# A change to a kernel

A Trainium2 kernel in raw Bass. Each change is traced through the code before it is run; then its result is given, and at the end why.

## The inputs

From the reference program:

~~~python
D_MODEL = 2048
BATCH = 1
SEQ = 256
DEPTH = 1
DA_HEADS = 4
DA_HD = 64
DA_W = DA_HEADS * 2 * DA_HD
SW_HEADS = 8
SW_KV = 2
SW_HD = 64
WINDOW = 128
SW_QW = SW_HEADS * SW_HD
SW_KW = SW_KV * SW_HD
MB_HEADS = 8
MB_HD = 64
MB_W = MB_HEADS * MB_HD
MB_BLOCK = 256
MB_TOPK = 3
MB_CHUNK = 32
Q_BLOCK = 128
N_BUCKETS = 32
MAX_DIST = 128
N_ATT_HEADS = DA_HEADS + SW_HEADS + MB_HEADS
N_BRANCH = 3
IN_W = 3 * DA_W + SW_QW + 2 * SW_KW + 3 * MB_W + N_BRANCH * D_MODEL
D_FF = 5632
CONV_W = 3
EPS = 1e-6
DEPTH_2 = 2
SB_HEADS = 8
SB_HEAD_DIM = 128
SB_WIDTH = SB_HEADS * SB_HEAD_DIM
POOL_WINDOWS = (2, 4, 8, 16)
POOL_GROUPS = len(POOL_WINDOWS)
POOL_WIDTH = D_MODEL - SB_WIDTH
POOL_GROUP_DIM = POOL_WIDTH // POOL_GROUPS
MIX_WIDTH = SB_WIDTH + POOL_WIDTH
EVEN_IN = 4 * SB_WIDTH + 2 * POOL_WIDTH
BLOCK_Q = 128
RWKV_HEAD_DIM = 64
RWKV_HEADS = D_MODEL // RWKV_HEAD_DIM
DECAY_LORA = 96
ICLR_LORA = 96
GN_EPS = 64e-5
L2_EPS = 1e-12
LN_EPS = 1e-5
N_EVEN = (DEPTH_2 + 1) // 2
def setup_inputs(seed=0):
    out = dict(first_inputs(seed))
    for name, value in second_inputs(seed + 1).items():
        if name != "x":
            out[name + "_2"] = value
    return out
def setup_inputs(seed=0):
    import zlib
    import numpy as np
    out = dict(_drawn_inputs(seed))
    spreads = {}
    factors = {'diff_subln_g': 3.129,
     'sinks': 5.254,
     'post_mix_g': 2.949,
     'pre_ffn_g': 3.091,
     'post_ffn_g': 4.315,
     'conv_b': 2.994,
     'od_w1_2': 8.0,
     'od_w2_2': 8.0,
     'od_a0_2': 7.562,
     'od_k_k_2': 23.03,
     'od_k_a_2': 4.981,
     'od_gn_w_2': 6.75,
     'od_gn_b_2': 25.304}
    for name, (base, spread) in spreads.items():
        noise = np.random.default_rng([zlib.crc32(name.encode()), seed]).standard_normal(out[name].shape)
        drawn = base * np.exp(spread * noise) if base else spread * noise
        out[name] = __import__('jax').numpy.asarray(drawn.astype(out[name].dtype))
    for name, factor in factors.items():
        out[name] = (out[name] * factor).astype(out[name].dtype)
    return out
~~~

## The kernel

This version passes the check below. Parts that the changes do not touch are left out, as marked.

~~~python
import math
from contextlib import ExitStack
import numpy as np
import concourse.bass as bass
from concourse import mybir
F32 = mybir.dt.float32
F32R = mybir.dt.float32r
ALU = mybir.AluOpType
ACT = mybir.ActivationFunctionType
AX = mybir.AxisListType
D = 2048
KT = D // 128
S = 256
# ... lines 14 to 77 left out
    at, out = 0, {}
# ... lines 79 to 85 left out
        self.weights = weights
# ... lines 87 to 92 left out
def build(nc, a, segments="ABCD"):
# ... lines 94 to 97 left out
    PH = 87
    def at(name, shape, dt, kb):
        return nc.alloc_sbuf_tensor_at(name, shape, dt, offset=BASE + int(kb * KB))
    semaphores = {}
    def sem(name):
        if name not in semaphores:
            semaphores[name] = ctx.enter_context(nc.semaphore(name))
        return semaphores[name]
# ... lines 106 to 115 left out
    ident = at("ident", [128, 128], F32, 80)
# ... lines 117 to 123 left out
    PS = [ctx.enter_context(nc.psum_tensor(f"bank{i}", [128, 512], F32)) for i in range(8)]
# ... lines 125 to 143 left out
    def load_weights(sp):
        for j in jobs:
            def one(p, g, c, wait=True, slot=0):
                w, k0, col, width = j.weights(p)
                if wait:
                    sp.wait_ge(sem("w_low_made"), g * 2 - 6)
# ... lines 150 to 152 left out
            if not j.looped:
                for p in range(j.panels):
                    for c in range(j.chunks):
                        if j.name == "odd_out" and p == 0 and c == 2:
                            group_loads(sp)
                            await_step(sp, "post_pool", "out", GROUPS - 1)
                        g = j.g0 + p * j.chunks + c
                        one(p, g, c, g >= 4, g % 4)
            else:
                first = 0
                if j.g0 == 0:
# ... lines 164 to 167 left out
                    first = 1
# ... lines 169 to 186 left out
    def split_units(eng, high, j, first, count, i=None):
# ... lines 188 to 220 left out
    def panel_products(pe, j, p_static, g, P, ready=None, each=None):
# ... lines 222 to 224 left out
        pe.wait_ge(sem("acc_free"), P + 1)
# ... lines 226 to 244 left out
    def evacuate(act, j, p_static, g_end, out, free=None, f=ACT.Copy):
# ... lines 246 to 251 left out
        act.activation(out(1), PS[2 * par + 1][:, 0:width], f).then_inc(sem("acc_free"), 1)
# ... lines 253 to 287 left out
    def run_vec(vec, j, post=None, each=None):
# ... lines 289 to 325 left out
    def turn_high(act, turn, out, scale=None):
        for n in range(turn.tiles // 2):
# ... lines 328 to 333 left out
            else:
                act.activation(out[:, 2 * n, :], bank[:, 0:256], ACT.Copy, scale=scale(2 * n))
                act.activation(out[:, 2 * n + 1, :], bank[:, 256:512], ACT.Copy,
                               scale=scale(2 * n + 1)).then_inc(sem("x_high_made"), 1)
    def turn_low(vec, turn, hi, lo, scale=None):
# ... lines 339 to 354 left out
    def turned_ready(pe, turn):
        def ready(c, k):
            if c is None:
                pe.wait_ge(sem("turned_read"), turn.first + turn.tiles // 2)
            elif k % 2 == 0:
                pe.wait_ge(sem("turned_read"), turn.first + 2 * c + k // 2 + 1)
# ... lines 361 to 372 left out
    def root_act(act, r):
        act.wait_ge(sem("mean_made"), r.first + 1)
        act.activation(stat[:, r.at], stat[:, r.at], ACT.Sqrt).then_inc(sem("root_made"), 1)
    def root_vec_2(vec, r):
        vec.wait_ge(sem("root_made"), r.first + 1)
        vec.reciprocal(stat[:, r.at], stat[:, r.at]).then_inc(sem("inverse_made"), 1)
        vec.wait_ge(sem("inverse_made"), r.first + 1)
# ... lines 380 to 392 left out
    def start_act(act):
        act.dma_start(X[:, :, :], XR).then_inc(sem("x_loaded"), 16)
        act.dma_start(ident[:, :], table("ident")).then_inc(sem("start_loaded"), 16)
# ... lines 396 to 412 left out
    def start_vec(vec):
        vec.memset(small[:, :], 0.0).then_inc(sem("acc_free"), 2)
# ... lines 415 to 475 left out
    def a_pool(gp):
# ... lines 477 to 487 left out
        for h in range(20):
            if h >= 4:
                gp.wait_ge(sem("scores"), last_use[h - 4] + 1)
# ... lines 491 to 507 left out
    def a_pe(pe):
# ... lines 509 to 514 left out
        def ft_ready(n):
            pe.wait_ge(sem("acc_free"), jq.p0 + jq.panels + 2)
# ... lines 517 to 519 left out
        for i in range(len(U) + 2):
            if i < len(U):
# ... lines 522 to 524 left out
                if i == 0:
                    pe.wait_ge(sem("turned_read"), TA_f.first + 11)
# ... lines 527 to 530 left out
                pe.matmul(bank[:, 0:128], FT[r, qt, 0:128], FT[r, kt, 0:128], start=False, stop=True,
                          skip_group_check=True)
                pe.matmul(bank[:, 128:384], FT[r, qt, 128:256], FT[r, kt, 0:256], start=False, stop=True,
                          skip_group_check=True).then_inc(sem("scores"), 1)
            if 1 <= i <= len(U):
# ... lines 536 to 539 left out
                for b in range(3):
                    tr = pe.transpose(PS[6 + n % 2][:, 128 * b:128 * b + 128], PR[n % 2][:, 128 * b:128 * b + 128],
                                      ident[:, :])
                tr.then_inc(sem("probs_transposed"), 1)
            if i >= 2:
# ... lines 545 to 552 left out
                pe.matmul(bank[:, 128:128 + w], pt[:, 256:384], PJ[:, 1, vc:vc + w], start=False, stop=True
                          ).then_inc(sem("values"), 1)
# ... lines 555 to 560 left out
        run_pe(pe, plan["branches"], lambda c, k: pe.wait_ge(sem("turned_read"), TA_y.first + 6) if k == 0 else None)
# ... lines 562 to 564 left out
    def a_act(act):
# ... lines 566 to 570 left out
        act.activation(small[:, 34:36], small[:, 32:34], ACT.Exp).then_inc(sem("lam_exps"), 1)
        run_act(act, plan["qkv"], lambda p, t: PJ[:, t, PANEL * p:PANEL * p + (PANEL if p < 7 else 256)])
        for i in range(len(U) + 1):
            if i < len(U):
# ... lines 575 to 578 left out
                if kind == "b":
                    s = h - 4
                    act.activation(small[:, 48 + 2 * s:50 + 2 * s], nstat[:, 2 * i:2 * i + 2], ACT.Exp,
                                   bias=sinks[:, s:s + 1])
                act.activation(PR[i % 2][:, 0:128], PS[4 + i % 2][:, 0:128], ACT.Exp,
                               bias=nstat[:, 2 * i:2 * i + 1], accum_out=small[:, 64 + 2 * i - 0:65 + 2 * i])
                act.activation(PR[i % 2][:, 128:384], PS[4 + i % 2][:, 128:384], ACT.Exp,
                               bias=nstat[:, 2 * i + 1:2 * i + 2], accum_out=small[:, 65 + 2 * i:66 + 2 * i]
                               ).then_inc(sem("probs"), 1)
            if i >= 1:
                n = i - 1
                act.wait_ge(sem("probs_transposed"), n + 1)
                if n >= 2:
                    act.wait_ge(sem("values"), n - 1)
# ... lines 593 to 614 left out
        square_sums(act, lambda t: YA[:, t, :], 10, JK,
                    lambda: act.wait_ge(sem("acc_free"), plan["mix_out"].p0 + 4 + 2))
# ... lines 617 to 622 left out
    def a_vec(vec):
# ... lines 624 to 635 left out
        vec.tensor_reduce(small[:, 32:34], lamv[:, 0:3:2, :], AX.X, ALU.add).then_inc(sem("lam_sums"), 1)
# ... lines 637 to 639 left out
        vec.scalar_tensor_tensor(out=small[:, 37:38], in0=small[:, 35:36], scalar=-0.2, in1=small[:, 34:35],
                                 op0=ALU.add, op1=ALU.subtract).then_inc(sem("a_vec"), 1)
# ... lines 642 to 644 left out
        vec.wait_ge(sem("acc_free"), jq.p0 + jq.panels + 2)
        vec.tensor_copy(KS[:, :, 0:64], PJ[:, :, 2112:2176])
        vec.tensor_copy(KS[:, :, 64:128], PJ[:, :, 2048:2112]).then_inc(sem("k_swapped"), 1)
        for n in range(11):
            vec.wait_ge(sem("turned"), TA_f.first + n + 1)
            q = n in (0, 1, 4, 5, 7, 8)
            m = TA_f.first + n
# ... lines 652 to 654 left out
        for i in range(len(U) + 2):
            if i < len(U):
                kind, h, qt, half, kt, vc, w, oc = U[i]
                vec.wait_ge(sem("scores"), i + 1)
# ... lines 659 to 666 left out
            if i >= 2:
                n = i - 2
                kind, h, qt, half, kt, vc, w, oc = U[n]
                vec.wait_ge(sem("values"), n + 1)
                sm = small[:, 64 + 2 * n:66 + 2 * n]
                if kind == "b":
                    s = h - 4
                    vec.tensor_tensor(sm, sm, small[:, 48 + 2 * s:50 + 2 * s], ALU.add).then_inc(sem("a_vec"), 1)
# ... lines 675 to 684 left out
                for t in range(2):
# ... lines 686 to 688 left out
                    elif kind == "a":
                        op = vec.scalar_tensor_tensor(out=PJ[:, t, oc:oc + w], in0=src, scalar=r, in1=TM[:, t, :],
                                                      op0=ALU.mult, op1=ALU.add)
# ... lines 692 to 699 left out
        vec.tensor_tensor(ya, ya, stat[:, 2:10].rearrange("p (t h) -> p t h", t=2).unsqueeze(3).to_broadcast([128, 2, 4, 128]),
# ... lines 701 to 703 left out
        def bias(p):
            P = panel_number(jg, p)
            vec.wait_ge(sem("acc_free"), P + 3)
# ... lines 707 to 709 left out
            vec.tensor_tensor(g, g, BG[q][:, :].unsqueeze(1).to_broadcast([128, 2, PANEL]), ALU.add
                              ).then_inc(sem("gate_biased"), 1)
        run_vec(vec, jg, bias)
        jb = plan["branches"]
        def mix(p):
            n, b = p // 3, p % 3
            vec.wait_ge(sem("acc_free"), jb.p0 + p + 3)
# ... lines 717 to 720 left out
            else:
# ... lines 722 to 724 left out
                vec.tensor_tensor(m, m, BR[p % 2][:, :, :], ALU.add).then_inc(sem("mix_made"), 1)
# ... lines 726 to 733 left out
    def add_normed(vec, y, col, row, done):
# ... lines 735 to 737 left out
        for t in range(2):
            vec.wait_ge(sem(done), t + 1)
            vec.tensor_tensor(X[:, t, :], X[:, t, :], y[:, t, :], ALU.add).then_inc(sem(done), 1)
# ... lines 741 to 751 left out
    CW = at("b_taps", [128, 2, 4, 4], F32, 86.5)
# ... lines 753 to 771 left out
    def b_pe(pe):
# ... lines 773 to 775 left out
        def turn_up(i, q, first=False):
            pe.wait_ge(sem("acc_free"), i * 2 + (j.p0 + q + 3))
            for b in range(2):
                if not first:
                    pe.wait_ge(sem("convolved"), i * 4 + (2 * q + b - 3))
                bank = PS[4 + 2 * q + b]
                for k in range(2):
                    for t in range(2):
                        f = 2 * b + k
                        tr = pe.transpose(bank[:, 256 * k + 128 * t:256 * k + 128 * t + 128],
                                          UP[q][:, t, 128 * f:128 * f + 128], ident[:, :])
# ... lines 787 to 803 left out
    def b_act(act):
# ... lines 805 to 815 left out
        def last_tap(i, q):
            act.wait_ge(sem("taps_ready"), i * 2 + (q + 1))
            for b in range(2):
                act.wait_ge(sem("up_turned"), i * 4 + (2 * q + b + 1))
                for k in range(2):
                    f = 2 * b + k
                    op = act.activation(CV[q][:, f, :], PS[4 + 2 * q + b][:, 256 * k:256 * k + 256], ACT.Identity,
                                        scale=CW[:, q, 2, f:f + 1], bias=CW[:, q, 3, f:f + 1])
# ... lines 824 to 859 left out
        square_sums(act, lambda t: YB[:, t, :], 14, JB2, lambda: act.wait_ge(sem("acc_free"), jd.p0 + 4 + 2))
        root_act(act, RT_f)
    JB2 = at("b_squares_out", [128, 1, D], F32, PH + 24)
    def b_vec(vec):
# ... lines 864 to 871 left out
        def panel(i, q, first=0, count=4):
            at = q * 4 + first
# ... lines 874 to 880 left out
        def older_taps(i, q, between=None):
            for b in range(2):
# ... lines 883 to 885 left out
                for k in range(2):
                    f = 2 * b + k
                    for lag in (1, 2):
                        src = PS[4 + 2 * q + b][:, 256 * k:256 * k + 256 - lag]
                        c = CV[q][:, f, lag:256]
                        op = vec.scalar_tensor_tensor(out=c, in0=src, scalar=CW[:, q, 2 - lag, f:f + 1], in1=c,
                                                      op0=ALU.mult, op1=ALU.add)
# ... lines 893 to 934 left out
        vec.wait_ge(sem("ffn_gain_loaded"), 16)
        vec.wait_ge(sem("x_back"), 16)
        add_normed(vec, YB, 14, RB, "ffn_added")
    SQB = 4 if "A" in segments else 1
    ch = at("c_x_high", [128, KT, S], F32R, PH)
    cl = at("c_x_low", [128, KT, S], F32R, PH + 16)
    PC = at("c_proj", [128, 2, 6144], F32, PH + 32)
    FC = at("c_feature_rows", [128, 16, S], F32, PH + 80)
    SP = [at(f"c_softplus{i}", [128, 384], F32, PH + 96 + 1.5 * i) for i in range(2)]
    TC = [at(f"c_log{i}", [128, 384], F32, PH + 99 + 1.5 * i) for i in range(2)]
    WT = [at(f"c_weights{i}", [128, 384], F32, PH + 102 + 1.5 * i) for i in range(2)]
    pools = at("c_pool_tables", [128, 4, 384], F32, PH + 105)
    prow = at("c_pool_scale", [128, 1024], F32, PH + 111)
    suffix = at("c_suffix", [128, 128], F32, PH + 115)
    m_ones = at("c_minus_ones", [128, 128], F32, PH + 115.5)
    before = at("c_before", [128, 128], F32, PH + 116)
    hidden = at("c_hidden", [128, 128], F32, PH + 116.5)
    PL = at("c_pooled", [128, 8, S], F32, PH + 80)
    WP = at("c_pool_weights", [128, 2, 4, 256], F32, PH + 88)
    YC = at("c_out", [128, 2, D], F32, PH + 80)
    LN = at("c_norm_rows", [128, 2, D], F32, PH + 96)
    if "C" in segments:
        w_ev = kview(a["ev_w_in_2"][0])
        add_job("even_qkv", lambda p: (w_ev, 0, (p if isinstance(p, int) else p[0] * 2 + p[1]) * PANEL, PANEL),
                6, 4, lambda p, c: (ch, cl, 4 * c), 2)
        add_job("even_rest", lambda p: (w_ev, 0, (6 + p) * PANEL, PANEL), 6, 4, lambda p, c: (ch, cl, 4 * c), 0)
        w_eo = kview(a["ev_w_out_2"][0])
        add_job("even_out", lambda p: (w_eo, 0, PANEL * p, PANEL), 4, 4, lambda p, c: (ch, cl, 4 * c), 0)
        TC_x, TC_f, TC_m = Turn(16, True), Turn(16, False), Turn(16, True)
    def diagonal(x):
        return x[:, :].rearrange("p (b s) -> p b s", b=3)[:, 0:3:2, :]
    def c_ready(e):
        if "B" in segments:
            e.wait_ge(sem("ffn_added"), 4)
        else:
            e.wait_ge(sem("x_loaded"), 16)
    def c_pool(gp):
        c_ready(gp)
        for g in range(4):
            gp.dma_start(pools[:, g, 0:256], table(f"pool{g}a")).then_inc(sem("c_loaded"), 16)
            gp.dma_start(pools[:, g, 256:384], table(f"pool{g}b")).then_inc(sem("c_loaded"), 16)
        gp.dma_start(prow[:, :], a["ev_pool_scale_2"][0].partition_broadcast(128)).then_inc(sem("c_loaded"), 16)
        gp.dma_start(suffix[:, :], table("suffix")).then_inc(sem("c_loaded"), 16)
        gp.dma_start(m_ones[:, :], table("minus_ones")).then_inc(sem("c_loaded"), 16)
        gp.dma_start(before[:, :], table("before")).then_inc(sem("c_loaded"), 16)
        gp.dma_start(hidden[:, :], table("hidden")).then_inc(sem("c_loaded"), 16)
        gp.wait_ge(sem("stick_values"), 8)
        for g in range(4):
            gp.dma_start(WP[:, :, g, :], a["ev_w_pool_2"][0, g].rearrange("(k p) n -> p k n", p=128)
                         ).then_inc(sem("pool_weights_loaded"), 16)
        gp.wait_ge(sem("mixed_made"), 12)
# ... lines 986 to 991 stand in the diff
        def rows(n):
            if n == 0:
                pe.wait_ge(sem("acc_free"), plan["even_qkv"].p0 + 6 + 2)
            m = TC_f.first + n
            pe.wait_ge(sem("turned_read"), m - 3)
            for k in (2 * n, 2 * n + 1):
                for t in range(2):
# ... lines 999 to 1041 stand in the diff
                          start=(k == 0), stop=True, skip_group_check=True)
                mm = pe.matmul(bank[:, 256 * k + 128:256 * k + 256], PC[:, 1, c:c + 128], pools[:, g, 256:384],
# ... lines 1044 to 1050 stand in the diff
            for t in range(2):
                for k in range(2):
                    mm = pe.matmul(bank[:, 256 * t:256 * t + 256], PL[:, 2 * g + k, 128 * t:128 * t + 128],
                                   WP[:, k, g, :], start=(k == 0), stop=(k == 1))
            mm.then_inc(sem("pool_products"), 1)
        def each(c):
# ... lines 1057 to 1068 stand in the diff
                lambda n: pe.wait_ge(sem("mixed_made"), 8 if n < 4 else 5 + n))
        run_pe(pe, plan["even_out"], turned_ready(pe, TC_m))
# ... lines 1071 to 1096 stand in the diff
        run_act(act, plan["even_out"], lambda p, t: YC[:, t, PANEL * p:PANEL * p + PANEL])
        norm_act(act, 0)
    def c_vec(vec):
        turn_low(vec, TC_x, ch, cl)
        run_vec(vec, plan["even_qkv"])
        freed = plan["even_rest"].p0 + 2
        def rows(n):
            m = TC_f.first + n
            vec.wait_ge(sem("turned"), m + 1)
# ... lines 1106 to 1138 stand in the diff
            vec.wait_ge(sem("pool_scaled"), g + 1)
            vec.wait_ge(sem("acc_free"), freed + 5 + g // 2)
            vec.tensor_tensor(pool_out(g), pool_out(g), PC[:, :, 5120 + 256 * g:5120 + 256 * g + 256], ALU.mult
                              ).then_inc(sem("mixed_made"), 1)
        def each(c):
# ... lines 1144 to 1160 stand in the diff
    NORMS = {}
    def norm_act(act, n):
        n = n if "C" in segments else 0
        act.wait_ge(sem("variance_ready"), n + 1)
        act.activation(nstat[:, 94:96], nstat[:, 94:96], ACT.Sqrt).then_inc(sem("deviation_made"), 1)
    def norm_vec(vec, y, rows, loaded, job, done, n):
        n = n if "C" in segments else 0
        steps = [9 * n]
        def step(op):
            steps[0] += 1
            op.then_inc(sem("norm_step"), 1)
        def behind(k=0):
            vec.wait_ge(sem("norm_step"), steps[0] - k)
        vec.wait_ge(sem("acc_free"), job.p0 + job.panels + 2)
        for t in range(2):
            step(vec.scalar_tensor_tensor(out=X[:, t, :], in0=X[:, t, :], scalar=ALPHA, in1=y[:, t, :],
                                          op0=ALU.mult, op1=ALU.add))
# ... lines 1178 to 1181 left out
        step(op)
# ... lines 1183 to 1186 left out
        step(op)
        behind()
        vec.tensor_scalar(nstat[:, 94:96], small[:, 49:52:2], LN_EPS, None, ALU.add).then_inc(sem("variance_ready"), 1)
        vec.wait_ge(sem("deviation_made"), n + 1)
        step(vec.reciprocal(small[:, 52:54], nstat[:, 94:96]))
        behind()
        for t in range(2):
            step(vec.tensor_scalar(X[:, t, :], X[:, t, :], small[:, 48 + 2 * t:49 + 2 * t], small[:, 52 + t:53 + t],
                                   ALU.subtract, ALU.mult))
        vec.wait_ge(sem(loaded), 32)
        for i, f in enumerate((ALU.mult, ALU.add)):
            for t in range(2):
                behind(1 if i == 0 or t == 0 else 0)
                op = vec.tensor_tensor(X[:, t, :], X[:, t, :], rows[:, i, :], f)
                if i == 0:
                    step(op)
# ... lines 1203 to 1272 left out
    STEPS = {
# ... lines 1274 to 1290 left out
        "post_pool": ["bonus", "gain", "bias", "with_bonus", "out"],
    }
    def mark(section, step, n):
        return n * len(STEPS[section]) + (STEPS[section].index(step) + 1)
    def await_step(eng, section, step, n):
        eng.wait_ge(sem(section), mark(section, step, n))
    def by_head(x):
        return x[:, :, :].rearrange("p t (h e) -> p (t h) e", e=64)
    def wide(col, n=64):
        return col.unsqueeze(2).to_broadcast([128, 8, n])
    def row(n, i):
        r = ROWS[n % 2][:, i, :] if i < GNW else GN_ROWS[n % 3][:, i - GNW, :]
        return r.unsqueeze(1).to_broadcast([128, 2, GW])
    def group_loads(sp):
        for par in range(2):
            sp.wait_ge(sem(f"rkvg_stored{par}"), 16 * 8)
        sp.wait_ge(sem("w_low_made"), 2 * (plan["odd_out"].g0 + 2))
        rows_of = lambda name: a[name][0].rearrange("h e -> (h e)") if name == "od_r_k_2" else a[name][0]
        for n in range(GROUPS):
            cols = slice(GW * n, GW * n + GW)
            def load(out, src, what):
                sp.dma_start(out, src).then_inc(sem(f"{what}_loaded{n % 3}"), 16)
            def load_kept(k, what):
                load(RKVG[n % 3][k][:, :, :], kept[k].rearrange("(t p) d -> p t d", p=128)[:, :, cols], what)
            if n >= 2:
                await_step(sp, "prep_pe", "lora", n - 2)
            for k, name in enumerate(("od_w2_2", "od_a2_2")):
                load(W2[n % 2][:, k, :], a[name][0][:, cols], "group")
            if n >= 2:
                await_step(sp, "prep_vec", "bonus_sum", n - 2)
# ... lines 1321 to 1324 left out
            if n >= 3:
                await_step(sp, "post_pool", "out", n - 3)
            for k in (2, 3):
                load_kept(k, "values")
            for k, name in enumerate(ROW_NAMES[GNW:]):
                load(GN_ROWS[n % 3][:, k, :], rows_of(name)[cols].partition_broadcast(128), "values")
# ... lines 1331 to 1334 left out
    def prep_pe(pe, n, part):
# ... lines 1336 to 1354 left out
        if part in (5, 6):
# ... lines 1356 to 1359 left out
            for j in (0, 1) if part == 5 else (2, 3):
# ... lines 1361 to 1363 left out
                for q, src in enumerate((AQ[par], tr, NEG_B[par], KH[par])):
                    tr_ = pe.transpose(PS[6 + j % 2][:, 128 * q:128 * q + 128], src[:, t, 128 * p:128 * p + 128],
                                       ident[:, :])
                tr_.then_inc(sem("prep_pe"), 1)
    def prep_act(act, n, part):
# ... lines 1369 to 1381 left out
        if part == 3:
            await_step(act, "prep_pe", "sums", n)
            cs = PS[6][:, :].rearrange("p (t n) -> p t n", t=2)
            act.activation(tr[:, :, :], cs, ACT.Exp, scale=-C)
            inc(act.activation(te[:, :, :], cs, ACT.Exp, scale=C))
            inc(act.activation(DSM[:, n % 3, 8:14], PS[7][:, 0:6], ACT.Exp, scale=-C))
            await_step(act, "prep_vec", "cs_before", n)
            inc(act.activation(tq[:, :, :], tq[:, :, :], ACT.Exp, scale=-C))
# ... lines 1390 to 1417 left out
    def prep_vec(vec, n, part):
# ... lines 1419 to 1422 left out
        if part == 1:
            await_step(vec, "prep_pe", "lora", n)
            for i, dst in enumerate((tw, ta)):
                inc(vec.tensor_tensor(dst[:, :, :], PS[6 + i][:, :].rearrange("p (t n) -> p t n", t=2), row(n, W0 + i),
                                      ALU.add))
        if part == 2:
            await_step(vec, "prep_act", "squares", n)
            inc(vec.tensor_reduce(sq, by_head(tq), AX.X, ALU.add))
# ... lines 1431 to 1436 left out
        if part == 3:
            inc(vec.scalar_tensor_tensor(out=tn[:, :, :], in0=ta[:, :, :], scalar=-1.0, in1=row(n, KA), op0=ALU.add,
                                         op1=ALU.mult))
            await_step(vec, "prep_vec", "a1", n)
            inc(vec.scalar_tensor_tensor(out=tn[:, :, :], in0=tn[:, :, :], scalar=1.0, in1=k[:, :, :], op0=ALU.add,
# ... lines 1442 to 1450 left out
        if part == 4:
# ... lines 1452 to 1454 left out
            inc(vec.tensor_reduce(DSM[:, n % 3, 16:24], by_head(tb), AX.X, ALU.add))
# ... lines 1456 to 1471 left out
    def score_vec(vec, n, part):
# ... lines 1473 to 1475 left out
        for h in range(2):
            vec.tensor_tensor(MBK[n % 2][:, :, part, h:4:2, :],
                              PS[6 + h][:, :].rearrange("x (p k m) -> x k p m", p=2, k=2),
                              both[:, :].unsqueeze(1).unsqueeze(1).to_broadcast([128, 2, 2, 128]), ALU.mult
                              ).then_inc(sem("score_vec"), 1)
    def bcast4(m):
        return m.unsqueeze(1).to_broadcast([128, 4, 64])
# ... lines 1483 to 1538 left out
    def state_pe(pe, n, step):
# ... lines 1540 to 1543 left out
        def every(bank, left, right):
            for t in range(2):
                for h in range(4):
                    for b in range(2):
                        s = half_of(b)
                        op = pe.matmul(PS[bank][s, head(t, h)], left(t, s, h), right(t, s, h),
                                       start=(t == 0 and h == 0), stop=True, skip_group_check=True)
            inc(op)
        if step == "r0":
# ... lines 1553 to 1556 left out
        if step == "w":
# ... lines 1558 to 1562 left out
        if step == "xq":
            every(2, lambda t, s, h: x[t][s, h, :], lambda t, s, h: AQ[par][s, t, 64 * h:64 * h + 64])
        if step == "s":
# ... lines 1566 to 1569 left out
            def into(c, h, col, left, right):
                t, b = CHUNKS[c]
                q, p = h % 2, h // 2
                op = pe.matmul(PS[4 + b][half_of(q), col + 64 * p:col + 64 * p + 64], left, right,
                               start=(b, q) not in begun, stop=True, skip_group_check=True)
                begun.add((b, q))
# ... lines 1576 to 1592 left out
        if step in ("p1", "p2"):
            c = int(step[1])
            await_step(pe, "state_vec", "rx13" if c == 1 else "u2", n)
            b = CHUNKS[c][1]
            for p in range(2):
                for q in range(2):
                    s = half_of(q)
                    col = ADD_AT[c] + 64 * p
                    op = pe.matmul(PS[4 + b][s, col:col + 64], GT[s, c - 1, p, :], UU[s, c, p, :],
                                   start=False, stop=True, skip_group_check=True)
            inc(op)
        if step == "o0":
            for t in range(2):
                for h in range(4):
                    for b in range(2):
                        s = half_of(b)
                        e = slice(64 * h, 64 * h + 64)
                        pe.matmul(PS[3][s, head(t, h)], mk[t][s, h, 64:128], v[s, t, e],
                                  start=(t == 0 and h == 0), stop=True, skip_group_check=True)
                for h in range(4):
                    for b in range(2):
                        s = half_of(b)
                        e = slice(64 * h, 64 * h + 64)
                        op = pe.matmul(PS[3][s, head(t, h)], mb[t][s, h, 64:128], WW[s, t, e],
                                       start=False, stop=True, skip_group_check=True)
            inc(op)
        if step == "ru":
            await_step(pe, "state_vec", "u3", n)
            for c in range(4):
                t, b = CHUNKS[c]
                for p in range(2):
                    for q in range(2):
                        s = half_of(q)
                        col = 128 * t + 64 * p
                        op = pe.matmul(PS[4 + q][half_of(b), col:col + 64], RX[s, c, p, :], UU[s, c, p, :],
                                       start=(t == 0 and p == 0), stop=True, skip_group_check=True)
            inc(op)
    def state_act(act, n, step):
        for name, bank, out in (("r0", 2, R0), ("w", 3, WW), ("xq", 2, XQ), ("o0", 3, O0)):
            if step == name:
# ... lines 1633 to 1635 left out
    def state_vec(vec, n, step):
        par = n % 2
        inc = lambda op: op.then_inc(sem("state_vec"), 1)
        def fresh(c):
            f = DSM[:, n % 3, 8:14].rearrange("p (k c) -> p k c", k=2)[:, :, c:c + 1].to_broadcast([128, 2, 64])
            inc(vec.tensor_tensor(UU[:, c + 1, :, :], pair(4 + CHUNKS[c][1], ADD_AT[c]), f, ALU.mult))
        def passed(c):
            inc(vec.tensor_tensor(GT[:, c - 1, :, :], pair(4 + CHUNKS[c][1], PASS_AT[c]),
                                  ident_b.unsqueeze(1).to_broadcast([128, 2, 64]), ALU.add))
        def reads(b):
            r = FR[par][:, 2 - 2 * b:4, 128 + 64 * b:192 + 64 * b]
            k = 2 + 2 * b
            inc(vec.tensor_tensor(RX[:, 2 - b:4:2, :, :].rearrange("p c k e -> p (c k) e") if b == 0 else
# ... lines 1649 to 1651 left out
                                  r if b == 0 else r.rearrange("p (c k) e -> p c k e", c=2), ALU.add))
        if step == "s":
# ... lines 1654 to 1659 left out
        if step == "p1":
            await_step(vec, "state_pe", "p1", n)
            fresh(1)
        if step == "p2":
            await_step(vec, "state_pe", "p2", n)
            fresh(2)
        if step == "ru":
# ... lines 1667 to 1670 left out
            for q in range(2):
                o = OO[:, :, :].rearrange("p t (k h e) -> p t k h e", k=2, h=2)[:, :, :, q, :]
                first = O0[:, :, :].rearrange("p t (k h e) -> p t k h e", k=2, h=2)[:, :, :, q, :]
                inc(vec.tensor_tensor(o, first, PS[4 + q][:, 0:256].rearrange("p (t k e) -> p t k e", t=2, k=2),
                                      ALU.add))
# ... lines 1676 to 1679 left out
    def pipeline(eng, level, state, prep, post, score):
# ... lines 1681 to 1685 left out
        for n in range(GROUPS + 1):
            for half in range(1, 11):
                if n < GROUPS:
                    level(eng, n, (half + 1) // 2, "TY"[half % 2])
                if n >= 1 and half in STATE_AT:
                    for step in STATE_AT[half]:
# ... lines 1692 to 1731 left out
    def post_pool(gp, n, part):
# ... lines 1733 to 1737 left out
        if part == 4:
# ... lines 1739 to 1742 left out
            await_step(gp, "post_pool", "bias", n)
# ... lines 1744 to 1754 left out
    def d_pool(gp):
# ... lines 1756 to 1760 left out
        for k, name in enumerate(GEMMS):
            j = plan["odd_" + name]
            for p in range(4):
                gp.wait_ge(sem("acc_free"), j.p0 + p + 3)
# ... lines 1765 to 1768 left out
        first = tables["level0"][0]
        gp.dma_start(d_tables[:, :], a["tables"][:, first:first + D_TABLES]).then_inc(sem("d_loaded"), 16)
# ... lines 1771 to 1774 left out
        for rows, n in ((STEPS_I, 40), (FIRST_I, 8)):
            gp.tensor_copy(rows[:, :, :, :].rearrange("p a h s -> p (a h) s"),
                           ident_b.unsqueeze(1).to_broadcast([128, n, 64])).then_inc(sem("identities_made"), 1)
        pipeline(gp, idle, idle, prep_pool, post_pool, idle)
        gp.wait_ge(sem("turned"), TD_o.first + 8)
# ... lines 1780 to 1801 left out
    def d_act(act):
# ... lines 1803 to 1823 left out
        for n, name in enumerate(GEMMS):
# ... lines 1825 to 1827 left out
            def each(c, n=n):
                first = 12 if n == 0 else 5
# ... lines 1830 to 1838 left out
    def d_vec(vec):
        def shift(i):
            k = slice(4 * i, 4 * i + 4)
            vec.wait_ge(sem("turned_read"), TD_x.first + 2 * i + 2)
# ... lines 1843 to 1885 left out
    with nc.Block() as block:
        @block.sync
        def _(sp):
            load_weights(sp)
            name, n = last[segments[-1]]
            sp.wait_ge(sem(name), n)
            sp.dma_start(OUTR, X[:, :, :]).then_inc(sem("stored"), 16)
            sp.wait_ge(sem("stored"), 16)
# ... lines 1894 to 1921 left out
def kernel(**inputs):
# ... lines 1923 to 1932 left out
    args["tables"] = nc.dram_tensor("in_tables", tables.shape, F32, kind="ExternalInput").ap()
# ... lines 1934 to 1937 left out
~~~

## The check

Each version is built for the chip and then run in the instruction-level simulator with its race detector on. The run must end, and the outputs must be finite and agree with the reference within bounds. A version can fail by a data race, a semaphore race, a deadlock, NaN or inf, wrong values, a read of memory that it has not written, or a refusal by the build. The simulator fills memory that was never written with NaN and refuses most reads of bytes that still belong to an earlier tile.

## Change 1, to the kernel above

~~~diff
--- before.py
+++ after.py
@@ -986,6 +986,9 @@
         for i, n in enumerate(("ln_g_2", "ln_b_2")):
             gp.dma_start(LN[:, i, :], a[n][0].partition_broadcast(128)).then_inc(sem("c_norm_loaded"), 16)
     STICK_AT, POOL_AT = 4, 16
+    def head_at(c, first):
+        i, odd = divmod(c - first, 2)
+        return i if not odd and 0 <= i < 8 else None
     def c_pe(pe):
         turn_pe(pe, TC_x, lambda k, t: X[:, t, 128 * k:128 * k + 128], lambda n: c_ready(pe))
         run_pe(pe, plan["even_qkv"], turned_ready(pe, TC_x))
@@ -999,43 +1002,40 @@
                     tr = pe.transpose(PS[4 + m % 4][:, 256 * (k % 2) + 128 * t:256 * (k % 2) + 128 * t + 128],
                                       PC[:, t, 128 * k:128 * k + 128], ident[:, :])
             tr.then_inc(sem("turned"), 1)
-        def stick(i):
-            if i == 0:
+        def scores(h):
+            if h == 0:
                 pe.wait_ge(sem("turned_read"), TC_f.first + 8)
                 pe.wait_ge(sem("c_loaded"), 16 * 13)
-            if i < 8:
-                h = i
-                bank = PS[4 + i % 2]
-                if i >= 2:
-                    pe.wait_ge(sem("stick_exp"), i - 1)
-                pe.matmul(bank[:, 0:256], FC[:, 8 + h, 0:128], FC[:, h, :], start=True, stop=True)
-                pe.matmul(bank[:, 256:384], FC[:, 8 + h, 128:256], FC[:, h, 128:256], start=False, stop=True,
-                          skip_group_check=True).then_inc(sem("stick_scores"), 1)
-            if 1 <= i <= 8:
-                n = i - 1
-                bank, sp = PS[4 + n % 2], SP[n % 2]
-                pe.wait_ge(sem("softplus_masked"), n + 1)
-                pe.matmul(bank[:, 0:384], suffix[:, :], sp[:, :], start=False, stop=True, skip_group_check=True)
-                pe.matmul(diagonal(bank[:, 0:384]), ident[:, :], hidden[:, :].unsqueeze(1).to_broadcast([128, 2, 128]),
-                          start=False, stop=True, skip_group_check=True)
-                pe.matmul(bank[:, 128:256], m_ones[:, :], sp[:, 256:384], start=False, stop=True,
-                          skip_group_check=True).then_inc(sem("stick_logs"), 1)
-            if i >= 2:
-                n = i - 2
-                bank, w = PS[6 + n % 2], WT[n % 2]
-                pe.wait_ge(sem("stick_exp"), n + 1)
-                if n >= 2:
-                    pe.wait_ge(sem("mixed_made"), n - 1)
-                v = [PC[:, t, 2048 + 128 * n:2048 + 128 * n + 128] for t in range(2)]
-                pe.matmul(bank[:, 0:128], w[:, 0:128], v[0], start=True, stop=True)
-                pe.matmul(bank[:, 128:256], w[:, 128:256], v[0], start=True, stop=False)
-                pe.matmul(bank[:, 128:256], w[:, 256:384], v[1], start=False, stop=True
-                          ).then_inc(sem("stick_values"), 1)
+            bank = PS[4 + h % 2]
+            if h >= 2:
+                pe.wait_ge(sem("stick_exp"), h - 1)
+            pe.matmul(bank[:, 0:256], FC[:, 8 + h, 0:128], FC[:, h, :], start=True, stop=True)
+            pe.matmul(bank[:, 256:384], FC[:, 8 + h, 128:256], FC[:, h, 128:256], start=False, stop=True,
+                      skip_group_check=True).then_inc(sem("stick_scores"), 1)
+        def logs(n):
+            bank, sp = PS[4 + n % 2], SP[n % 2]
+            pe.wait_ge(sem("softplus_masked"), n + 1)
+            pe.matmul(bank[:, 0:384], suffix[:, :], sp[:, :], start=False, stop=True, skip_group_check=True)
+            pe.matmul(diagonal(bank[:, 0:384]), ident[:, :], hidden[:, :].unsqueeze(1).to_broadcast([128, 2, 128]),
+                      start=False, stop=True, skip_group_check=True)
+            pe.matmul(bank[:, 128:256], m_ones[:, :], sp[:, 256:384], start=False, stop=True,
+                      skip_group_check=True).then_inc(sem("stick_logs"), 1)
+        def values(n):
+            bank, w = PS[6], WT[n % 2]
+            pe.wait_ge(sem("stick_exp"), n + 1)
+            if n >= 1:
+                pe.wait_ge(sem("mixed_made"), n)
+            v = [PC[:, t, 2048 + 128 * n:2048 + 128 * n + 128] for t in range(2)]
+            pe.matmul(bank[:, 0:128], w[:, 0:128], v[0], start=True, stop=True)
+            pe.matmul(bank[:, 128:256], w[:, 128:256], v[0], start=True, stop=False)
+            pe.matmul(bank[:, 128:256], w[:, 256:384], v[1], start=False, stop=True
+                      ).then_inc(sem("stick_values"), 1)
         def pool_sums(g):
-            bank = PS[4 + g]
+            bank = PS[7]
             if g == 0:
                 pe.wait_ge(sem("acc_free"), plan["even_rest"].p0 + 4 + 2)
-                pe.wait_ge(sem("mixed_made"), 8)
+            else:
+                pe.wait_ge(sem("pool_scaled"), g)
             for k in range(2):
                 c = 4096 + 256 * g + 128 * k
                 pe.matmul(bank[:, 256 * k:256 * k + 256], PC[:, 0, c:c + 128], pools[:, g, 0:256],
@@ -1044,7 +1044,7 @@
                                start=False, stop=True, skip_group_check=True)
             mm.then_inc(sem("pool_sums"), 1)
         def pool_products(g):
-            bank = PS[4 + g]
+            bank = PS[7]
             if g == 0:
                 pe.wait_ge(sem("pool_weights_loaded"), 64)
             pe.wait_ge(sem("pooled"), g + 1)
@@ -1057,12 +1057,12 @@
             if c < STICK_AT:
                 rows(2 * c)
                 rows(2 * c + 1)
-            if STICK_AT <= c < STICK_AT + 10:
-                stick(c - STICK_AT)
-            if POOL_AT <= c < POOL_AT + 4:
-                pool_sums(c - POOL_AT)
-            if POOL_AT + 2 <= c < POOL_AT + 6:
-                pool_products(c - POOL_AT - 2)
+            for step, first in ((scores, STICK_AT), (logs, STICK_AT + 2), (values, STICK_AT + 4)):
+                if head_at(c, first) is not None:
+                    step(head_at(c, first))
+            if c >= POOL_AT:
+                g, odd = divmod(c - POOL_AT, 2)
+                (pool_products if odd else pool_sums)(g)
         run_pe(pe, plan["even_rest"], each=each)
         pe.wait_ge(sem("pool_scaled"), 4)
         turn_pe(pe, TC_m, lambda k, t: PC[:, t, 128 * k:128 * k + 128],
@@ -1071,26 +1071,27 @@
     def c_act(act):
         turn_high(act, TC_x, ch)
         run_act(act, plan["even_qkv"], lambda p, t: PC[:, t, bass.ds((p[0] * 2 + p[1]) * PANEL, PANEL)])
-        def stick(i):
-            if i < 8:
-                t = TC[i % 2]
-                act.wait_ge(sem("stick_scores"), i + 1)
-                if i >= 2:
-                    act.wait_ge(sem("softplus_made"), i - 1)
-                act.activation(t[:, :], PS[4 + i % 2][:, 0:384], ACT.Abs).then_inc(sem("softplus_parts"), 1)
-                act.wait_ge(sem("softplus_parts"), 3 * i + 1)
-                act.activation(t[:, :], t[:, :], ACT.Exp, scale=-1.0).then_inc(sem("softplus_parts"), 1)
-                act.wait_ge(sem("softplus_parts"), 3 * i + 2)
-                act.activation(t[:, :], t[:, :], ACT.Ln, bias=1.0).then_inc(sem("softplus_parts"), 1)
-            if i >= 1:
-                n = i - 1
-                act.wait_ge(sem("stick_logs"), n + 1)
-                if n >= 2:
-                    act.wait_ge(sem("stick_values"), n - 1)
-                act.activation(WT[n % 2][:, :], PS[4 + n % 2][:, 0:384], ACT.Exp).then_inc(sem("stick_exp"), 1)
+        def softplus(i):
+            t = TC[i % 2]
+            act.wait_ge(sem("stick_scores"), i + 1)
+            if i >= 2:
+                act.wait_ge(sem("softplus_made"), i - 1)
+            act.activation(t[:, :], PS[4 + i % 2][:, 0:384], ACT.Abs).then_inc(sem("softplus_parts"), 1)
+            act.wait_ge(sem("softplus_parts"), 3 * i + 1)
+            act.activation(t[:, :], t[:, :], ACT.Exp, scale=-1.0).then_inc(sem("softplus_parts"), 1)
+            act.wait_ge(sem("softplus_parts"), 3 * i + 2)
+            act.activation(t[:, :], t[:, :], ACT.Ln, bias=1.0).then_inc(sem("softplus_parts"), 1)
+        def weights(n):
+            act.wait_ge(sem("stick_logs"), n + 1)
+            if n >= 2:
+                act.wait_ge(sem("stick_values"), n - 1)
+            act.activation(WT[n % 2][:, :], PS[4 + n % 2][:, 0:384], ACT.Exp).then_inc(sem("stick_exp"), 1)
         def each(c):
-            if STICK_AT < c <= STICK_AT + 9:
-                stick(c - STICK_AT - 1)
+            if c % 4 == 0 and c // 4 in (1, 2, 5):
+                act.preload_act_table_set("natural_log_exp_and_others")
+            for step, first in ((softplus, STICK_AT + 1), (weights, STICK_AT + 3)):
+                if head_at(c, first) is not None:
+                    step(head_at(c, first))
         run_act(act, plan["even_rest"], lambda p, t: PC[:, t, (6 + p) * PANEL:(7 + p) * PANEL], None, None, each,
                 lambda p: ACT.Copy if p in (2, 3) else ACT.Silu)
         turn_high(act, TC_m, ch)
@@ -1106,33 +1107,31 @@
             vec.tensor_scalar(FC[:, 2 * n:2 * n + 2, :], PS[4 + m % 4][:, :].rearrange("p (k s) -> p k s", k=2),
                               128 ** -0.5 if n < 4 else 1.0, None, ALU.mult).then_inc(sem("turned_read"), 1)
         mask = before[:, :].unsqueeze(1).to_broadcast([128, 2, 128])
-        def stick(i):
+        def softplus(i):
             if i == 0:
                 vec.wait_ge(sem("c_loaded"), 16 * 13)
-            if i < 8:
-                sp = SP[i % 2]
-                vec.wait_ge(sem("softplus_parts"), 3 * i + 3)
-                if i >= 2:
-                    vec.wait_ge(sem("stick_logs"), i - 1)
-                vec.scalar_tensor_tensor(out=sp[:, :], in0=PS[4 + i % 2][:, 0:384], scalar=0.0, in1=TC[i % 2][:, :],
-                                         op0=ALU.max, op1=ALU.add).then_inc(sem("softplus_made"), 1)
-                vec.wait_ge(sem("softplus_made"), i + 1)
-                vec.tensor_tensor(diagonal(sp), diagonal(sp), mask, ALU.mult).then_inc(sem("softplus_masked"), 1)
+            sp = SP[i % 2]
+            vec.wait_ge(sem("softplus_parts"), 3 * i + 3)
             if i >= 2:
-                n = i - 2
-                vec.wait_ge(sem("stick_values"), n + 1)
-                vec.wait_ge(sem("acc_free"), freed + 1 + n // 4)
-                vec.tensor_tensor(PC[:, :, 128 * n:128 * n + 128], PS[6 + n % 2][:, 0:256].rearrange("p (t e) -> p t e", t=2),
-                                  PC[:, :, 3072 + 128 * n:3072 + 128 * n + 128], ALU.mult).then_inc(sem("mixed_made"), 1)
+                vec.wait_ge(sem("stick_logs"), i - 1)
+            vec.scalar_tensor_tensor(out=sp[:, :], in0=PS[4 + i % 2][:, 0:384], scalar=0.0, in1=TC[i % 2][:, :],
+                                     op0=ALU.max, op1=ALU.add).then_inc(sem("softplus_made"), 1)
+            vec.wait_ge(sem("softplus_made"), i + 1)
+            vec.tensor_tensor(diagonal(sp), diagonal(sp), mask, ALU.mult).then_inc(sem("softplus_masked"), 1)
+        def gated_head(n):
+            vec.wait_ge(sem("stick_values"), n + 1)
+            vec.wait_ge(sem("acc_free"), freed + 1 + n // 4)
+            vec.tensor_tensor(PC[:, :, 128 * n:128 * n + 128], PS[6][:, 0:256].rearrange("p (t e) -> p t e", t=2),
+                              PC[:, :, 3072 + 128 * n:3072 + 128 * n + 128], ALU.mult).then_inc(sem("mixed_made"), 1)
         def pooled(g):
             vec.wait_ge(sem("pool_sums"), g + 1)
-            vec.tensor_copy(PL[:, 2 * g:2 * g + 2, :], PS[4 + g][:, :].rearrange("p (k s) -> p k s", k=2)
+            vec.tensor_copy(PL[:, 2 * g:2 * g + 2, :], PS[7][:, :].rearrange("p (k s) -> p k s", k=2)
                             ).then_inc(sem("pooled"), 1)
         def pool_out(g):
             return PC[:, :, 1024 + 256 * g:1024 + 256 * g + 256]
         def scaled(g):
             vec.wait_ge(sem("pool_products"), g + 1)
-            vec.tensor_tensor(pool_out(g), PS[4 + g][:, :].rearrange("p (t n) -> p t n", t=2),
+            vec.tensor_tensor(pool_out(g), PS[7][:, :].rearrange("p (t n) -> p t n", t=2),
                               prow[:, 256 * g:256 * g + 256].unsqueeze(1).to_broadcast([128, 2, 256]), ALU.mult
                               ).then_inc(sem("pool_scaled"), 1)
         def gated(g):
@@ -1144,17 +1143,19 @@
             if 1 <= c <= 4:
                 rows(2 * c - 2)
                 rows(2 * c - 1)
-            if STICK_AT < c <= STICK_AT + 10:
-                stick(c - STICK_AT - 1)
-            if POOL_AT < c <= POOL_AT + 4:
-                pooled(c - POOL_AT - 1)
-            if POOL_AT + 2 < c <= POOL_AT + 6:
-                scaled(c - POOL_AT - 3)
-            if POOL_AT + 5 < c <= POOL_AT + 7:
-                gated(c - POOL_AT - 6)
+            for step, first in ((softplus, STICK_AT + 1), (gated_head, STICK_AT + 5)):
+                if head_at(c, first) is not None:
+                    step(head_at(c, first))
+            if c > POOL_AT:
+                g, odd = divmod(c - POOL_AT, 2)
+                if odd:
+                    pooled(g)
+                else:
+                    scaled(g - 1)
         run_vec(vec, plan["even_rest"], None, each)
-        gated(2)
-        gated(3)
+        scaled(3)
+        for g in range(4):
+            gated(g)
         turn_low(vec, TC_m, ch, cl)
         run_vec(vec, plan["even_out"])
         norm_vec(vec, YC, LN, "c_norm_loaded", plan["even_out"], "even_normed", 0)
~~~

### Trace

**Step 1. The hunks in order.**
- Hunk 1 adds `head_at(c, first)`, which maps even offsets 0..14 to heads 0..7.
- Hunk 2 (PE) splits `stick(i)` into `scores`, `logs` and `values`. Values move from `PS[6 + n % 2]` to `PS[6]`, with a wait `mixed_made >= n`. `pool_sums` moves to `PS[7]`, loses `mixed_made >= 8` and gains `pool_scaled >= g`.
- Hunk 3 moves `pool_products` to `PS[7]`.
- Hunk 4 is the PE `each(c)`: one head per two chunks, with pool work from c = 16 on, sums at even c and products at odd c.
- Hunk 5 (Act) splits into `softplus` and `weights` and adds `preload_act_table_set` at c = 4, 8, 20.
- Hunk 6 (Vec) splits into `softplus` and `gated_head`. It reads `PS[6]` and `PS[7]`.
- Hunk 7 is the Vec `each(c)`: `pooled` at odd c > 16, `scaled(g - 1)` at even c. `scaled(3)` and all four `gated` come after the run.

**Step 2. The timetable by number.** `even_rest` has 6 panels of 4 chunks, so c runs over 0..23.
- PE: `scores(h)` at c = 4+2h (4..18), `logs(n)` at 6+2n (6..20), `values(n)` at 8+2n (8..22).
- PE pool: `pool_sums(g)` at 16, 18, 20, 22 and `pool_products(g)` at 17, 19, 21, 23.
- Act: `softplus(i)` at 5+2i, `weights(n)` at 7+2n.
- Vec: `softplus(i)` at 5+2i, `gated_head(n)` at 9+2n (9..23), `pooled(g)` at 17+2g, `scaled(0..2)` at 18, 20, 22.

The bodies of `run_pe`, `run_act` and `run_vec` are left out, so the exact place of `each` within a chunk is unknown. The order of the `each` calls among themselves is that of c.

**Step 3. Do the attention waits have producers early enough?** The first trip is head 0. `scores(0)` at PE c=4 feeds Act `softplus(0)` and then Vec at c=5. `logs(0)` at PE c=6 waits `softplus_masked >= 1`, which comes from Vec c=5. `weights(0)` at Act c=7 waits `stick_logs >= 1` from c=6. `values(0)` at PE c=8 waits `stick_exp >= 1` from c=7.

A middle trip is head 4. `values(4)` at c=16 waits `stick_exp >= 5` (Act c=15) and `mixed_made >= 4` (`gated_head(3)`, Vec c=15). `gated_head(3)` waits `stick_values >= 4` from PE c=14.

The last head has `scores(7)` at c=18, which waits `stick_exp >= 7`. `if h >= 2: pe.wait_ge(sem("stick_exp"), h - 1)` in fact gives 6, from `weights(5)` at Act c=17. Each of these waits points to a lower c, or from Vec to Act at the same c, so this chain alone has no cycle.

**Step 4. Are banks 6 and 7 reused safely?** `PS[6]`: `values(n)` for n >= 1 waits `mixed_made >= n`, the completion of `gated_head(n-1)`, which read that bank. `PS[7]`: `pool_products(g)` waits `pooled >= g + 1`, and `pool_sums(g)` waits `pool_scaled >= g`. The earlier `rows` contents of both banks were read before `turned_read >= TC_f.first + 8`, awaited in `scores(0)`. Those waits order each reader before the next writer. Dropping `mixed_made >= 8` from `pool_sums` causes no bank fault, since bank 7 no longer holds values.

**Step 5. Did the dropped wait also guard memory? Is `PL` over `FC` still safe?** `PL` starts at PH+80 and takes 8 KiB. `FC` starts at PH+80 and takes 16 KiB. So `pooled(g)` writes the bytes of `FC[:, 2g:2g+2, :]`. `pooled(0)` follows `pool_sums(0)` at c=16. `FC` rows 0 and 1 were read by `scores(0)` and `scores(1)` at c=4 and 6, and the Trainium skill's TensorE page states that matmuls start and complete in program order. `pooled(3)` overwrites rows 6 and 7 after c=22, while `scores(7)` is at c=18. The low half is safe.

**Step 6. What is in the high half?** `WP` starts at PH+88 and takes 2·4·256·4 = 8192 bytes. That is `FC[:, 8:16, :]`, the rows `scores` reads as `FC[:, 8 + h, ...]`. Its loader is `c_pool`, which no hunk touches:
`gp.wait_ge(sem("stick_values"), 8)`
followed by four DMAs, each with `.then_inc(sem("pool_weights_loaded"), 16)`. The memory is protected by this wait. The question is whether the new timetable can meet it.

`stick_values` rises by one per `values(n)`, so 8 needs `values(7)`, at PE c=22. The consumer is in `pool_products`:
`if g == 0: pe.wait_ge(sem("pool_weights_loaded"), 64)`
and `pool_products(0)` is now at PE c=17.

**Step 7. Following the PE queue to that point.**
- PE c=16 issues `scores(6)`, `logs(5)`, `values(4)` and `pool_sums(0)`. `stick_values` can reach 5.
- `pool_sums(0)` waits `acc_free >= p0 + 6`, four evacuated panels, whose last chunk is c=15. Nothing printed prevents that.
- PE c=17: `head_at` gives None for all three steps because the offsets are odd. `divmod(1, 2)` is (0, 1), so `pool_products(0)` runs and waits for `pool_weights_loaded` = 64.
- GpSimd stands at `stick_values >= 8` with the value at 5. The four weight DMAs are not issued, and `pool_weights_loaded` stays at 0.
- `values(5)`, `values(6)` and `values(7)` stand at c=18, 20, 22 behind the waiting PE instruction in the same instruction stream.

The printed lines show no other increment of either semaphore. The cycle is PE waits for the DMA, the DMA waits for GpSimd, and GpSimd waits for PE's later matmuls. No timing of the other engines breaks it.

Before the change `values(7)` was `stick(9)` at c=13 and `pool_products(0)` came at c=18, so the load had its trigger first. Spreading heads over two chunks moved the trigger past its consumer.

**Step 8. Could a failure come earlier?** Vec `each(17)` does `pooled(0)` after `pool_sums(0)`, fine. The preload at c=4 names `natural_log_exp_and_others`, a set the Trainium skill lists with both exp and ln. Whether the builder offers that method is not shown in the printed lines, which leaves a small chance of a refusal. `TC`, `SP` and `WT` still alternate by head, guarded by `softplus_made`, `stick_logs` and `stick_values`. `logs` adds into the bank opened by `scores(n)` with `start=True`, and the other head's `scores` uses the other bank, so the written bits are not cleared in between.

**Step 9. Tail.** `scaled(3)` and `gated(0..3)` raise `mixed_made` to 12 after `run_vec`. `scaled(3)` waits for `pool_products(3)`, which sits far behind the block, and the `gated` calls come after it in the same stream, so none of them runs.

**Step 10. Weighing.** The cycle at PE c=17 is certain on every schedule. Bank reuse and the `PL` overlap close by their waits. A refusal over the preload call is only possible. The forecast is a hang: PE waiting on `pool_weights_loaded`, GpSimd on `stick_values >= 8`, and all others starving behind them.

Verdict before the run: it deadlocks (chance of passing: 3 in 100).

### Result

The version deadlocked.

~~~text
DeadlockException: Deadlock detected!
simulate(): machine quiescent with 11 timeline(s) still parked — deadlock:
  Core 0: PE waits for PL, PL waits for PE.
  The program has branches, so an instruction said to be still to come may never run.
  Core 0: PE is stuck at I-6425 (EventSemaphore, just before kernel.py:1053): pool_weights_loaded (Sem155) is 0 and must be >= 64. PL I-18634 (DMACopy, kernel.py:983) would add 16, but PL is stuck at it; 3 more instructions would add to it.
  Core 0: PL is stuck at I-18634 (DMACopy, kernel.py:983): stick_values (Sem152) is 5 and must be >= 8. PE I-6467 (Matmult, kernel.py:1031) would add 1, but comes 37 instructions after I-6425, where PE is stuck; 2 more instructions would add to it.
  Core 0: DVE is stuck at I-16994 (TensorTensor, kernel.py:185): w_high_made (Sem176) is 568 and must be >= 569. ACT I-14328 (Activation, kernel.py:181) would add 1, but ACT is stuck at it; 199 more instructions would add to it.
  Core 0: SP is stuck at I-796 (DMACopy, kernel.
~~~

## Trying a fix

Steps 6 and 7 found this cycle: PE needs `pool_weights_loaded` >= 64 and has 0; PL needs `stick_values` >= 8 and has 5. `WP` needs bytes free by c=17: the transposed key columns of `PC`, which `scaled(g)` overwrites only after `pool_products(g)`.

~~~diff
--- before.py
+++ after.py
@@ -951,5 +951,5 @@
     hidden = at("c_hidden", [128, 128], F32, PH + 116.5)
     PL = at("c_pooled", [128, 8, S], F32, PH + 80)
-    WP = at("c_pool_weights", [128, 2, 4, 256], F32, PH + 88)
+    WP = PC[:, :, 1024:2048].rearrange("p k (g n) -> p k g n", g=4)
     YC = at("c_out", [128, 2, D], F32, PH + 80)
     LN = at("c_norm_rows", [128, 2, D], F32, PH + 96)
@@ -979,5 +979,5 @@
         gp.dma_start(before[:, :], table("before")).then_inc(sem("c_loaded"), 16)
         gp.dma_start(hidden[:, :], table("hidden")).then_inc(sem("c_loaded"), 16)
-        gp.wait_ge(sem("stick_values"), 8)
+        gp.wait_ge(sem("turned"), TC_f.first + 8)
         for g in range(4):
             gp.dma_start(WP[:, :, g, :], a["ev_w_pool_2"][0, g].rearrange("(k p) n -> p k n", p=128)
~~~

`rows(7)` at c=3 ends the reads of `PC` columns 1024 to 2047, so the load no longer needs a value matmul. Each weight block is exactly `pool_out(g)`, and `scaled(g)` waits for its product. No space is added, and the weight load leaves `FC` alone. The risks are the sliced view, left-out semaphore code and a fault in the rest of the pool timetable that the hang hid; the printed waits there point backwards. Chance of passing: 87 in 100.

The patched version passed the check.

The run confirms that the patched timetable ends with agreeing outputs; it was not run on a chip. The patch cures the cycle and keeps the spread heads. It gives up only the separate place of `WP`: its layout is now tied to `pool_out(g)`. The forecast's "the printed waits there point backwards" is false: `pool_products(0)` at PE c = 17 waits for `pooled(0)` at Vec c = 17, the same chunk.

## Why change 1 failed

The deciding rule comes from the code: a wait cannot be met when the increment it needs stands later in an instruction stream that is itself held by a result the waiting engine gives only after that wait. In the passing kernel the eighth increment of `stick_values` came from `stick(9)` at c = 13, before `pool_products(0)` at c = 18. A chip would hang too; the Trainium skill's page on debugging hangs lists unsatisfiable semaphore waits as a cause.

The trace in hindsight. The forecast was right, by the real cause. Steps 6 and 7 decided it.

Step 3 says `scores(7)` "waits `stick_exp >= 7`"; `h - 1` gives 6, as its next sentence corrects.

Step 9 says "`scaled(3)` and `gated(0..3)` raise `mixed_made` to 12"; `scaled` increments `pool_scaled`, and the four `gated` calls alone take `mixed_made` from 8 to 12.

The doubt over `preload_act_table_set` is settled for the build: the failing version was built and ran to the deadlock, and the patched version passed with the call in place. The place of `each` within a chunk rested on left-out lines, but the cycle does not depend on it.

To carry over. When a change respaces work on one engine, recount every threshold wait on other engines that the work feeds, including those in code no hunk touches, and check that, in the engine's own instruction stream, the last increment such a wait needs still comes before the first wait for what it releases. If such a wait also guards reused bytes, compare which rows each load overwrites with which reads have finished.
